# A change to a kernel

A Trainium2 kernel in raw Bass. Each change is traced through the code before it is run; then its result is given, and at the end why.

## The inputs

From the reference program:

~~~python
D_MODEL = 2048
BATCH = 1
SEQ = 256
DEPTH = 2
DEC_BATCH = 8
DEC_SEQ = 1
PAST_LEN = 256
PAGE_SIZE = 128
HS = 64
D_A = D_MODEL // 2
H_A = D_A // HS
R_W = 64
R_A = 64
R_V = 32
GN_EPS = 64e-5
HD = 64
D_B = D_MODEL // 2
H_B = D_B // HD
G_KV = 4
R_Q = H_B // G_KV
KV_W = G_KV * HD
CMP_LEN = 32
CMP_STRIDE = 16
CMP_HID = 128
SEL_LEN = 64
N_TOP = 16
WIN = 512
Q_BLOCK = 32
NUM_BUCKETS = 32
MAX_DIST = 128
SCALE = HD ** -0.5
A_COLS = 4 * D_A + R_W + R_A
B_COLS = 2 * D_B + 6 * KV_W + 3 * H_B
IN_COLS = A_COLS + B_COLS + 2 * D_MODEL
ALPHA = (2 * DEPTH) ** 0.25
BETA = (8 * DEPTH) ** -0.25
LN_EPS = 1e-5
NEG = -1e30
kernel_name = 'hybrid_rwkv7_nsa_decoder_step'
~~~

The reference program's inputs, by name, type and shape:

~~~text
x_prompt: float32 [1, 256, 2048]
x_sample: float32 [8, 1, 2048]
cache_kv: float32 [2, 20, 128, 4, 4, 64]
cache_win_kv: float32 [2, 8, 256, 2, 4, 64]
state_wkv: float32 [2, 8, 16, 64, 64]
state_shift: float32 [2, 8, 4224]
page_table: int32 [8, 2]
w_in: float32 [2, 2048, 11952]
mu_shift: float32 [2, 4224]
rw_w0: float32 [2, 1024]
rw_w2: float32 [2, 64, 1024]
rw_a0: float32 [2, 1024]
rw_a2: float32 [2, 64, 1024]
rw_kk: float32 [2, 1024]
rw_ka: float32 [2, 1024]
rw_rk: float32 [2, 16, 64]
rw_gn_g: float32 [2, 1024]
rw_gn_b: float32 [2, 1024]
rw_v0: float32 [1, 1024]
rw_v1: float32 [1, 1024, 32]
rw_v2: float32 [1, 32, 1024]
cmp_w1: float32 [2, 2, 2048, 128]
cmp_b1: float32 [2, 2, 128]
cmp_w2: float32 [2, 2, 128, 64]
cmp_b2: float32 [2, 2, 64]
rel_bias: float32 [32, 16]
w_up_a: float32 [2, 1024, 2048]
w_up_b: float32 [2, 1024, 2048]
w_out: float32 [2, 2048, 2048]
ln_g: float32 [2, 2048]
ln_b: float32 [2, 2048]
~~~

## The kernel

This version passes the check below. Parts that the changes do not touch are left out, as marked.

~~~python
import math
from contextlib import ExitStack
import numpy as np
import concourse.bass as bass
from concourse import mybir
F32 = mybir.dt.float32
I32 = mybir.dt.int32
ALU = mybir.AluOpType
ACT = mybir.ActivationFunctionType
AX = mybir.AxisListType
P = 128
D = 2048
KT = D // P
SEQ, NB = 256, 8
T = SEQ + NB
DEPTH = 2
HD = 64
NG, NH = 4, 16
R0, K0, V0, LO, Z0 = 0, 8, 16, 24, 25
Q0, KV0, GL, ZB0 = 33, 41, 53, 54
A_TILES = 33
H_TILES = 62
C = 64
NCH = SEQ // C
NPAIR = 8
NQUAD = NPAIR // 2
LEVELS = 5
NBLK = 15
NSQ = NB + 1
CMP_N = 2 * NSQ * 16
UNITS = 8
KEYS = SEQ + 1
A_COLS = 4224
GL_COL = 6784
TAIL_COL = GL_COL + 48
NEG = -1e30
ALPHA = (2 * DEPTH) ** 0.25
LN_EPS, GN_EPS = 1e-5, 64e-5
DECAY = -math.exp(-0.5)
SCALE = HD ** -0.5
MU, PW0, PA0, PKK, PKA, PRK, PGG, PGB, PV0 = 0, 33, 41, 49, 57, 65, 73, 81, 89
LNG, LNB, CB1, B2K = 97, 113, 129, 131
N_PAR = 132
OM, W0H, A0H, V0H, KA1 = 0, 33, 41, 49, 57
N_DER = 66
EPS = 65
HEAD = 12
SPLIT = 12
SPLIT_LAST = 10
IDENT, ONES, BLOCK = 0, 1, 2
N_MATS = 3
SMALL_C = N_MATS * P
STRICT, INCL, LV0, EYE, LV0T = 0, 1, 2, 8, 9
N_SMALL = 10
SCAN_C = SMALL_C + N_SMALL * C
SEL_W = 98 + P
SELT_C = SCAN_C + SEQ + 2 + SEL_W
MASK_C = SELT_C + 2 * P
N_CONST = MASK_C + NB
TILES = ([("lo", LO)] + [("kv", KV0 + i) for i in range(8, 12)] + [("gl", GL)] + [("q", Q0 + i) for i in range(8)]
         + [("zb", ZB0 + i) for i in range(8)] + [("gb", i) for i in range(16)] + [("ga", i) for i in range(8)])
N_TILES = len(TILES)
EARLY = 20
MAIN = ([("v", V0 + i) for i in range(8)] + [("k", K0 + i) for i in range(8)] + [("r", R0 + i) for i in range(8)]
        + [("z", Z0 + i) for i in range(8)] + [("kv", KV0 + i) for i in range(8)])
MAINS = len(MAIN) // 2
K_PAIR, R_PAIR, KV_PAIR = 4, 8, 16
NORM_PAIR = 10
LAST_ODD, EVENS = MAINS - 1 - MAINS % 2, (MAINS + 1) // 2
PAIRED = [("ga", i) for i in range(8, 16)] + [("up", i // 2 + i % 2 * 8) for i in range(16)] + [("out", i) for i in range(16)]
GATES, UPS, PAIRS = 4, 8, 8
OUTS = GATES + UPS
BOTH = OUTS + PAIRS
HALF = T // 2
BLK = KT // 2
QK = BLK // 2
PRODUCTS = 7
UNITS_OF_PAIR = PRODUCTS * BLK
HEAD_AT, HVAR_AT = 28, 48
X_PARTS = [0, 2, 4, 8, 12]
FIRST = {}
for number, (kind, _) in enumerate(TILES):
    FIRST.setdefault(kind, number)
GB_AT = [*range(V0, V0 + 9), KV0 + 6, KV0 + 7, KV0 + 10, KV0 + 11, GL, KV0, KV0 + 1]
BEHIND = {"low": 16, "bon": 4, "a1": 11, "tok": 7}
# ... lines 86 to 89 left out
BEHIND_MIX = {"v0": 4, "v1": 4, "v2": 4, "v3": 4, "vec": 101, "mu": 5, "mu2": 3, "sq": 0, "var": 10, "gbc": 5, "bc2": 5,
# ... lines 91 to 100 left out
    for L in range(DEPTH):
# ... lines 102 to 112 left out
UPTO = plan()
def bucket(d):
    if d < 16:
        return max(d, 0)
    return min(31, 16 + int(math.log(d / 16) / math.log(8) * 16 + 1e-9))
def constants():
# ... lines 119 to 125 left out
    scan = np.tile((np.arange(SEQ) % C != 0)[None], (P, 1))
# ... lines 127 to 133 left out
    def __init__(self, sem, rounds):
        self.sem, self.value, self.passed, self.names = sem, {}, [0], []
        for it, names in enumerate(rounds):
            for name in names.split():
                self.names.append((it, name))
                self.value[it, name] = len(self.names)
            self.passed.append(len(self.names))
        self.k = 0
    def done(self, ins, it, name):
        assert self.names[self.k] == (it, name), ((it, name), self.names[self.k])
        self.k += 1
        ins.then_inc(self.sem, 1)
def hybrid_trunk(nc, ins, outs):
# ... lines 147 to 149 left out
    with ExitStack() as ctx:
        def sb(name, shape, dt=F32):
            return ctx.enter_context(nc.sbuf_tensor(name, shape, dt))
        def sem(name):
            return ctx.enter_context(nc.semaphore(name))
        XT = sb("XT", [P, KT, T])
        H = sb("H", [P, H_TILES, T])
        WT = sb("WT", [P, 2, KT, P])
        CM = sb("CM", [P, N_CONST])
        PICK = sb("PICK", [48, 96])
        TOEP = sb("TOEP", [P, NH, 2 * P])
        BS = sb("BS", [P, KEYS + NBLK])
        PT = sb("PT", [P, DEPTH, N_PAR])
        PD = sb("PD", [P, DEPTH, N_DER])
        SHT = sb("SHT", [P, DEPTH, A_TILES, NB])
        SHO = sb("SHO", [P, A_TILES, NB + 1])
        VF = sb("VF", [P, 8, T])
        VT = sb("VT", [P, 3, 4 * P])
        GT = sb("GT", [P, 2, 48])
        GS = sb("GS", [P, 3, NB])
        KCT = sb("KCT", [P, 2, NSQ * NBLK])
        KNVC = sb("KNVC", [P, NSQ * 4 * HD])
        KN = KNVC[:, 0:8 * T].rearrange("p (t n) -> p t n", n=T)
        VC = KNVC[:, 0:8 * HD].rearrange("p (i n) -> p i n", n=4 * HD)
# ... lines 174 to 177 left out
        PAGES = sb("PAGES", [1, 2 * NB], I32)
        ARENA_N = 11860
        ARENA = sb("ARENA", [P, ARENA_N])
        used = [0]
        def fresh():
            used[0] = 0
        def take(rows, *shape):
            n = int(np.prod(shape))
            a = ARENA[0:rows, used[0]:used[0] + n]
            used[0] += n
            assert used[0] <= ARENA_N, used
            if len(shape) == 2:
                a = a.rearrange("p (a b) -> p a b", b=shape[1])
            if len(shape) == 3:
                a = a.rearrange("p (a b c) -> p a b c", b=shape[1], c=shape[2])
            return a
        PB = ctx.enter_context(nc.psum_tensor("PB", [P, 8, 512], F32))
        def cm(i, n=1):
            return CM[:, i * P:(i + n) * P]
        def small(i, n=1):
            return CM[:, SMALL_C + i * C:SMALL_C + (i + n) * C]
        SCAN = CM[:, SCAN_C:SCAN_C + SEQ]
        ROWOK = CM[:, SCAN_C + SEQ:SCAN_C + SEQ + 1]
        ident = cm(IDENT)
        def to_row(k):
            at = SELT_C - SEL_W + 98 - 2 * (k // 4)
            return slice(32 * (k % 4), 32 * (k % 4) + 32), CM[:, at:at + 32]
        def from_row(k):
            j, v = k % 4, k // 4
            return slice(32 * j, 32 * j + 32), CM[32 * j:32 * j + 32, SELT_C + v * P:SELT_C + v * P + P]
        MASK = CM[:, MASK_C:MASK_C + NB]
        fresh()
        TLO, VV1, SQ = take(P, T), take(P, T), take(P, 8, T)
        RN = take(P, T)
        used[0] -= 9 * T
        AR = take(P, 2 * NCH, 2 * C).rearrange("p q (x n) -> p q x n", x=2)
        BT, KTT, VS, GP = take(P, 2, SEQ), take(P, 2, SEQ), take(P, 2, T), take(P, 2 * NCH, C + 1)
        ST = take(P, 4, C).rearrange("p (i w) n -> p i w n", w=2)
        at_chunks = used[0]
        TH, AV = (take(P, 2 * n, T).rearrange("p (i w) n -> p i w n", w=2) for n in (3, 2))
        LW, CS, GI = take(P, 2, T), take(P, 2, SEQ), take(P, 2, SEQ)
        TMP, BB, KP, RK = (take(P, 2, T) for _ in range(4))
        KF = RK
        used[0] = at_chunks + 6528
        SV = take(P, 6, C)
        YL = [VT[:, j, :].rearrange("p (q n) -> p q n", n=C) for j in range(3)] + [take(P, 2 * NCH, C)]
# ... lines 224 to 226 left out
        XX, YY, LM = take(P, 4 * NCH, C), take(P, 2 * NCH, C), take(P, 2 * NCH, C)
        TOK = take(P, 6, NCH * C).rearrange("p (i w) (c n) -> p i w c n", w=2, n=C)
        LT = take(P, 2 * NCH, C)
        RS, US, STD = take(P, 2, C), take(P, 2, C), take(P, 2, C)
# ... lines 231 to 234 left out
        CTX = take(P, NSQ * 2, 8, NG * 8)
# ... lines 236 to 240 left out
        HX, HY, HT = take(P, 2, 270), take(P, 2, 270), take(P, 2, 270)
        fresh()
        SS = [(take(P, 4, P), take(P, 4, 2 * P)) for _ in range(3)]
        PTS, PCT, VCP = take(P, 2, 2, 3 * P), take(P, NG, SEQ), take(P, 4 * HD)
        SCA = ARENA[:, used[0] - 2816:used[0] - 1792].rearrange("p (g t r n) -> p g t r n", t=2, r=4, n=32)
        NMC, RSC, CGC = (take(P, 2, NG, 4) for _ in range(3))
        NM, RSM, CG = ([take(P, 2, 4) for _ in range(3)] for _ in range(3))
# ... lines 248 to 251 left out
        KTS = [a.rearrange("p (m r t n) -> p m r t n", r=2, t=2, n=KEYS) for a in slots]
        SVS = [a[:, 0:NB // 2 * 1024].rearrange("p (m i n) -> p m i n", i=4, n=256) for a in slots]
        fresh()
        TZB = take(P, 8, T)
        used[0] = slot
        QZ = take(P, NB * 2, 32).rearrange("p (b t) n -> p b t n", t=2)
        SAS, SCS, SNEW = take(P, 2, KEYS), take(P, 16), take(P, 2, NB)
        NMS, RSS, RRS, CGS, GSR = (take(P, 3) for _ in range(5))
        GSM = take(P, 3, NB)
        PTZ = take(P, 4 * NB, 32).rearrange("p (i b) n -> p i b n", b=NB)
        PCZ, PNT, OS = take(P, NB, 32), take(NB, 2, P), take(P, 256)
        assert used[0] <= at_att
        fresh()
        LSQ = H[:, V0:V0 + KT, :]
        LST, LSUM = take(P, T), take(P, T)
        LMA, LDA, LDQ, LVA = (take(P, T) for _ in range(4))
        at_last = used[0]
        take(P, T + 2)
        FT = take(P, 2, T + 2)
# ... lines 271 to 273 left out
        PW = [[block_of(queries, 0), block_of(queries, BLK * P), block_of(KNVC, 0), block_of(KNVC, BLK * P)],
              [WT[:, 0, 0:BLK, :], WT[:, 0, BLK:KT, :], WT[:, 1, 0:BLK, :], WT[:, 1, BLK:KT, :]]]
        spare = flat(H[:, ZB0:ZB0 + 8, :])
        MW = [[block_of(queries, 0), block_of(queries, BLK * P), block_of(spare, 0), block_of(spare, BLK * P)], PW[1]]
        UWA = [queries[:, 0:KT * P].rearrange("p (h n) -> p h n", h=2), WT[:, 0].rearrange("p (h k) n -> p h (k n)", h=2)]
        UWB = [KNVC[:, 0:KT * P].rearrange("p (h n) -> p h n", h=2), WT[:, 1].rearrange("p (h k) n -> p h (k n)", h=2)]
        at_up = ARENA_N - 4 * BLK * HALF
        UT = ARENA[:, at_up:ARENA_N].rearrange("p (i k n) -> p i k n", i=4, n=HALF)
        OT = ARENA[:, at_up - 4 * BLK * HALF:at_up].rearrange("p (i k n) -> p i k n", i=4, n=HALF)
        MT = OT
        assert used[0] <= at_up - 4 * BLK * HALF
        XGS = ARENA[:, at_up:at_up + (KT - 1) * (T + 2)].rearrange("p (k n) -> p k n", n=T + 2)
        XGL = ARENA[:, at_last:at_last + T + 2]
        scaled_x = lambda k, n=T + 2: XGS[:, k, 0:n] if k < KT - 1 else XGL[:, 0:n]
        OS1, OS3, OS2, OS4 = (block_of(flat(TOEP), i * BLK * P) for i in range(4))
        FA, FB = flat(VT)[:, 0:2 * T], flat(VT)[:, 2 * T:4 * T]
        FM = [FA, FB]
        FU = [flat(VT)[:, 4 * T + h * HALF:4 * T + (h + 1) * HALF] for h in range(2)]
# ... lines 292 to 307 left out
        S = {}
        def steps(phase, rounds, **engines):
            for e, names in engines.items():
                S[phase + "_" + e] = Steps(sem(phase + "_" + e), [names(i) if callable(names) else names for i in range(rounds)])
# ... lines 312 to 314 left out
        steps("par", 1, v="om half ka eps")
        steps("low", DEPTH, v=" ".join(f"kk{i}" for i in range(8)) + " max rs kn kn2", a=lambda L: " ".join(f"sq{i}" for i in range(8)) + " lo" + (" vv" if L else "") + " sqrt", t=lambda L: ("vv " if L else "") + "ss bc bc2")
        steps("rw", DEPTH * NQUAD,
              t="low bon a1 tok " + " ".join(f"y{j} z{j}" for j in lv) + " " + " ".join(f"r{c} u{c} s{c} o{c}" for c in ch),
              a="th exp sv lt tok " + " ".join(f"y{j}" + (" tokb" if j == 1 else "") for j in lv) + " " + " ".join(f"r{c} u{c}" for c in ch),
              v=lambda it: ("lw one gate cum kb kf kp rk at rt bt kt " + ("vd vg vm " if it >= NQUAD else "") + "bon g40 g41 x0 x1 x2 lm1 "
                            + " ".join(f"lm{j + 1} z{j}" for j in range(1, LEVELS)) + f" z{LEVELS} st " + " ".join(f"d{c} s{c} o{c}" for c in ch)))
        steps("yl", DEPTH, p="zero")
        steps("mix", DEPTH, a="half tanh gates pick", t="v0 v1 v2 v3 gates pick", v="gl gate")
        steps("mixv", DEPTH, a="v0 v1 v2 v3")
        steps("rs", DEPTH, t="vec y", v="vec " + " ".join(f"m1{h} sa{h} w{h} m2{h} s1{h} m3{h} s2{h} m4{h} y{h}" for h in range(2)) + " y2 out")
        steps("gn", DEPTH, t="mu mu2 var bc bc2", v="yc yc2 eps rs yn yn2 aff bon sz out", a="sq sq2 tanh sqrt")
        steps("cm", DEPTH * 2, a="ctx th", t="h out", v="x0 x x2 x3 x4 g out")
        steps("cb", DEPTH, t="sc pt", v="zero add max sub sum rc cg ok ps", a="exp pt")
        steps("sc", DEPTH * UNITS, t="s0 s1 s", v="add max", a="exp")
        steps("pv", DEPTH * UNITS, t="pt0 pt1 o", v="rc cg ps", a="pt0 pt1")
        steps("po", DEPTH * UNITS, v="o")
# ... lines 332 to 337 left out
        steps("gp", DEPTH * GATES, t="st1 st2 st3 st4p st4", v="f11 v y fin", a="c d u tanh")
        steps("gt", DEPTH, v="t1 t3 t2 t4")
        steps("ut", DEPTH, v="t1a t3a t2a t4a t1b t3b t2b t4b")
        steps("up", DEPTH * UPS, t="st1a st1b st2a st2b st3 p4a st4a p4b st4b", v="f11a f11b va vb ya yb fa fb ga gb sum",
              a="ca cb da db ua ub")
        steps("xa", DEPTH, a="scale")
        steps("xg", DEPTH - 1, a=" ".join(f"x{k}" for k in range(KT)))
        steps("ft", DEPTH - 1, a="t0 t1", v="mean c0 n0 lo whole c1 n1")
        steps("op", DEPTH * PAIRS, t="st1 st2 st3 st4p st4", v="a11 d1 a22 d2 a21 b22 d3")
        steps("os", DEPTH * BOTH, v="s2 s4", p=lambda it: "s1 s3" if it % BOTH else "s3 s1")
        steps("ot", DEPTH, v="t1a t3a t2a t4a t1b t3b t2b t4b t1c t3c t2c t4c t1d t3d t2d t4d")
        sums_and_heads = " ".join(f"sum{i}" for i in range(1, HEAD)) + " hm hc0 sum12 sum13 hc1 hc2 ycb0 ycb1 d e "
        steps("ln", DEPTH, t="head hvar mu var",
              v=lambda L: sums_and_heads + ("yca0 yca1 rs yn0 yn1 yn2 yca2 yn3 yn4 " + " ".join(f"aff{i}" for i in range(SPLIT, KT)) if L + 1 < DEPTH
                                            else "mean yca0 yca1 rs yn0 yn1 yn2 yn4 " + " ".join(f"aff{i}" for i in (*range(12, KT), *range(SPLIT_LAST, 12)))),
              a=lambda L: "hq0 hq1 hq2 hv sq0 sq1 sqrt " + " ".join(f"aff{i}" for i in range(SPLIT if L + 1 < DEPTH else SPLIT_LAST)),
              p=lambda L: "" if L + 1 < DEPTH else "yca1 yca2 yn3")
        parts = [(0, 1), (1, 4), (4, 8), (8, 12), (12, 16)]
        stores = [(0, 3), (3, 6), (6, 8), (12, 16), (8, 10), (10, 12)]
        def step(key, it, name):
            return S[key].sem, S[key].value[it, name]
        def on(eng, key, it, name):
            eng.wait_ge(*step(key, it, name))
        def before(eng, key, it):
            if S[key].passed[it]:
                eng.wait_ge(S[key].sem, S[key].passed[it])
        def mark(key, it, ins, name):
            S[key].done(ins, it, name)
        def parts_of(a, j):
            return a.rearrange("p (b two m) -> p b two m", two=2, m=2 ** j)
        def left(a, j):
            return parts_of(a, j)[:, :, 0, :]
        def right(a, j):
            return parts_of(a, j)[:, :, 1, :]
        def packed_half(a, j):
            return a.rearrange("p (b m) -> p b m", m=2 ** j)
        def projected(eng, L, kind, i=0):
            if kind == "r":
                eng.wait_ge(*step("mm_v", L * MAINS + R_PAIR + i // 2, "mix" + "ab"[i % 2]))
                return
            if kind == "kv" and i < 8:
                eng.wait_ge(*step("mp_a", L * MAINS + KV_PAIR + i // 2, "om"))
                return
            n = L * N_TILES + FIRST[kind] + (i - 8 if kind == "kv" else i)
            eng.wait_ge(tile_out[n % 2], n // 2 + 1)
        def all_projected(eng, L, kind, i):
            n = L * N_TILES + FIRST[kind] + i
            eng.wait_ge(tile_out[n % 2], n // 2 + 1)
            eng.wait_ge(tile_out[1 - n % 2], (n - 1) // 2 + 1)
        def pairs_in_slots(mains, boths):
            return mains * (MAINS // 2) + boths * (BOTH // 2)
        def loads_of_slot(L, i, u):
            return u + 1 + pairs_in_slots(L + (i > 1), L)
        def main_loaded(eng, L, m, b):
            if m % 2:
                before_it = L * N_TILES // 2 + 1 + pairs_in_slots(L, L)
                eng.wait_ge(w_in_slot[b // 2][b % 2], 16 * (before_it + m // 2 + 1))
            else:
                eng.wait_ge(w_in_main[b], 16 * (L * EVENS + m // 2 + 1))
        def pair_step(L, g, name):
            if g < GATES:
                return step("gp_t", L * GATES + g, name)
            if g < OUTS:
                return step("up_t", L * UPS + g - GATES, {"st2": "st2b", "st3": "st3", "st4": "st4b"}[name])
            return step("op_t", L * PAIRS + g - OUTS, name)
        def pair_loaded(eng, L, g, b):
            if g % 2:
                eng.wait_ge(w_in_slot[b // 2][b % 2], 16 * ((L + 1) * N_TILES // 2 + pairs_in_slots(L + 1, L) + g // 2 + 1))
            else:
                eng.wait_ge(w_in_pair[b], 16 * (L * BOTH // 2 + g // 2 + 1))
        def a_tile(L, kind, t):
            return VF[:, t - V0, :] if kind == "v" and L == 0 else H[:, t, :]
        block = ctx.enter_context(nc.Block())
        @block.sync
        def _(sp):
            def load_x(q):
                i, j = X_PARTS[q], (X_PARTS + [KT])[q + 1]
                sp.dma_start(XT[:, i:j, :], x_t[:, i:j, :]).then_inc(d_x[q], 16)
            def load_quarter(q):
                for s in range(2):
                    sp.dma_start(WT[:, s, 4 * q:4 * q + 4, :], w_all[0, s, :, 4 * q:4 * q + 4, :]).then_inc(w_first[s][q], 16)
            def load_block(L, g, b):
                done = w_in_slot[b // 2][b % 2] if g % 2 else w_in_pair[b]
                sp.dma_start(PW[g % 2][b], w_all[L, N_TILES + 2 * MAINS + 2 * g + b // 2, :, BLK * (b % 2):BLK * (b % 2) + BLK, :]).then_inc(done, 16)
            def load_main(L, m, b):
                done = w_in_slot[b // 2][b % 2] if m % 2 else w_in_main[b]
                sp.dma_start(MW[m % 2][b], w_all[L, N_TILES + 2 * m + b // 2, :, BLK * (b % 2):BLK * (b % 2) + BLK, :]).then_inc(done, 16)
# ... lines 425 to 495 left out
            for n in range(2, DEPTH * N_TILES):
# ... lines 497 to 512 left out
                elif i == 2:
                    load_mains(L)
                    sp.wait_ge(*step("mp_t", last, "st1"))
                    sp.wait_ge(*step("ms_p", last, "s3"))
                    sp.wait_ge(*step("ms_v", last, "s4"))
                elif i == 3:
                    sp.wait_ge(*step("mp_t", last, "st4p"))
                elif i > 3:
                    sp.wait_ge(tile_done[s], u)
# ... lines 522 to 524 left out
            for i, j in stores:
                if j <= SPLIT_LAST:
                    sp.wait_ge(*step("ln_a", DEPTH - 1, f"aff{j - 1}"))
                else:
                    sp.wait_ge(*step("ln_v", DEPTH - 1, f"aff{j - 1}"))
                sp.dma_start(y_t[:, i:j, :], XT[:, i:j, :]).then_inc(st_y, 16)
            sp.wait_ge(st_y, 16 * len(stores))
        @block.gpsimd
        def _(po):
            def dma(out, in_, s):
                po.dma_start(out, in_).then_inc(s, 16)
# ... lines 536 to 566 left out
            for L in range(DEPTH):
# ... lines 568 to 592 left out
                def load_pages(kd):
                    for b in range(NB):
                        for pg in range(2):
                            page = po.value_load(PAGES[0:1, b * 2 + pg:b * 2 + pg + 1], min_val=0, max_val=n_phys - 1)
                            dma(CTX[:, 2 * b + pg, :, :], c_cmp[L, page, kd], d_page)
# ... lines 598 to 611 left out
                def load_keys(b):
                    slot = KTS[b % 2][:, b // 2]
                    for pg in range(2):
                        page = po.value_load(PAGES[0:1, b * 2 + pg:b * 2 + pg + 1], min_val=0, max_val=n_phys - 1)
                        dma(slot[:, 0, :, pg * P:pg * P + P], c_sel[L, page, :, 0:2, :], d_att[b % 2])
                    dma(slot[:, 1, :, 0:SEQ], c_win[L, b, :, 0:2, :], d_att[b % 2])
# ... lines 618 to 636 left out
                for g in range(1, BOTH):
# ... lines 638 to 645 left out
                        two = lambda a: a.rearrange("p (h k) n -> p h (k n)", h=2)
                        mark("os_p", L * BOTH + g, add(two(OS1), half(wb, 0), half(wb, 1), ALU.add), "s1")
                        pair_loaded(po, L, g, 0)
                        pair_loaded(po, L, g, 1)
                        mark("os_p", L * BOTH + g, add(two(OS3), half(wa, 0), half(wb, 0), ALU.subtract), "s3")
                    else:
                        mark("os_p", L * BOTH + g, add(OS1, w[2], w[3], ALU.add), "s1")
                        pair_loaded(po, L, g, 0)
                        mark("os_p", L * BOTH + g, add(OS3, w[0], w[2], ALU.subtract), "s3")
            last = DEPTH - 1
            spread = lambda a, n: a.unsqueeze(1).broadcast_to([P, n, T])
            po.wait_ge(*step("ln_v", last, "mean"))
            for i, j, name in ((6, 8, "yca1"), (8, 12, "yca2")):
                mark("ln_p", last, add(XT[:, i:j, :], XT[:, i:j, :], spread(LMA[:, :], j - i), ALU.subtract), name)
            po.wait_ge(*step("ln_p", last, "yca2"))
            po.wait_ge(*step("ln_v", last, "rs"))
            mark("ln_p", last, add(XT[:, 8:12, :], XT[:, 8:12, :], spread(LST[:, :], 4), ALU.mult), "yn3")
            po.wait_ge(st_shift, DEPTH * 16)
            po.wait_ge(st_kv, DEPTH * 16)
            po.wait_ge(st_win, DEPTH * NPAIR * 16)
            po.wait_ge(st_wkv, DEPTH * NPAIR * 16)
            po.wait_ge(st_swkv, DEPTH * 32)
        @block.tensor
        def _(pe):
            mm, tr = nc.tensor.matmul, nc.tensor.transpose
            at = [0]
            def transpose(out, in_):
                return tr(out, in_, ident[0:in_.shape[0], 0:in_.shape[0]])
            def project(*place):
                while at[0] < UPTO[place]:
                    n, k = divmod(at[0], KT)
# ... lines 677 to 693 left out
            def two_tiles():
                for k in range(KT):
                    if k in X_PARTS:
                        pe.wait_ge(d_x[X_PARTS.index(k)], 16)
                    for s in range(2):
                        if k % 4 == 0:
                            pe.wait_ge(w_first[s][k // 4], 16)
                        ins = mm(PB[:, 6 + s, 0:T], WT[:, s, k, :], XT[:, k, :], start=k == 0, stop=k == KT - 1)
                        if k == KT - 1:
                            ins.then_inc(tile_done[s], 1)
                at[0] += 2 * KT
# ... lines 705 to 717 left out
            def main_pair(L, m):
# ... lines 719 to 723 left out
                if m > 1:
                    pe.wait_ge(*step("mp_v", it - 2, "fin"))
                elif m and L:
                    pe.wait_ge(*step("ft_a", L - 1, "t1"))
                main_loaded(pe, L, m, 0)
                for k in range(BLK):
                    if L and m == 0:
                        pe.wait_ge(*step("ln_a", L - 1, f"aff{k}"))
                    mm(a, w[0][:, k, :], XT[:, k, t0], start=k == 0, stop=k == BLK - 1)
                main_loaded(pe, L, m, 1)
                for k in range(BLK):
                    if L and m == 0:
                        pe.wait_ge(*step("ln_a" if BLK + k < SPLIT else "ln_v", L - 1, f"aff{BLK + k}"))
                    ins = mm(b, w[1][:, k, :], XT[:, BLK + k, t0], start=False, stop=k == BLK - 1, skip_group_check=True)
                mark("mp_t", it, ins, "st1")
# ... lines 739 to 904 left out
            def keep_busy(x, bank, n):
                for _ in range(n):
                    mm(PB[:, bank, 0:T], x[:, 0:P], x, start=True, stop=True)
# ... lines 908 to 911 left out
            for L in range(DEPTH):
                if L == 0:
                    two_tiles()
                for m in range(MAINS):
                    main_pair(L, m)
                    if m == NORM_PAIR:
# ... lines 918 to 928 left out
                        mark("low_t", L, ins, "ss")
                pe.wait_ge(*step("low_v", L, "rs"))
                pe.wait_ge(*step("mp_v", L * MAINS + MAINS - 1, "fin"))
                for k in range(6):
# ... lines 933 to 943 left out
                    def wait(*pairs):
                        for key, name in pairs:
                            pe.wait_ge(*step(key, it, name))
# ... lines 947 to 993 left out
                    def beside(j, q, ra):
                        w, c = divmod(q, NCH)
                        k = (2 * w + 1) * NCH + c
                        hm = home(w, ra)
                        if j == 1:
                            return mm(PB[hm, 1 + w, q * C:q * C + C], BT[ra, w, c * C:c * C + C], small(EYE)[ra], start=True, stop=True)
                        weights = {2: G4[hm, k, 0, :], 3: TOK[hm, 0, 1 - w, c, :], 4: TOK[hm, 2, w, c, :]}[j]
                        x = G4[hm, k, 1, :] if j == 3 else TOK[hm, 0, 1 - w, c, :]
                        to, bank = {2: (hm, 1 + w), 3: (hm, 3), 4: (ra, 2 - w)}[j]
                        first = {2: c == 0, 3: q == 0, 4: False}[j]
                        return mm(PB[to, bank, q * C:q * C + C], weights, x, start=first, stop=True, skip_group_check=True)
# ... lines 1005 to 1114 left out
                project(L, "var")
                pe.wait_ge(*step("gn_v", L, "rs"))
                for k in range(6):
                    rows, sel = from_row(k)
                    ins = mm(PB[:, k, 0:T], sel, GNR[rows, :], start=True, stop=True)
                mark("gn_t", L, ins, "bc")
                project(L, "gbc")
                pe.wait_ge(*step("gn_v", L, "yn"))
                for k in range(6, 8):
                    rows, sel = from_row(k)
# ... lines 1125 to 1156 left out
                def half(e):
                    return slice(e * HD, e * HD + HD)
# ... lines 1159 to 1292 left out
                out_pair(L, PAIRS - 2, 0, HEAD_AT)
                pe.wait_ge(*step("ln_v", L, f"sum{HEAD - 1}"))
                mark("ln_t", L, mm(PB[:, 2, 0:T], cm(ONES), LSUM[:, :], start=True, stop=True), "head")
                out_pair(L, PAIRS - 2, HEAD_AT, UNITS_OF_PAIR)
                out_pair(L, PAIRS - 1, 0, HVAR_AT)
                for k in range(HEAD):
                    pe.wait_ge(*step("ln_a", L, f"hq{k // 4}"))
                    rows = slice(32 * (k % 4), 32 * (k % 4) + 32)
                    ins = mm(PB[rows, 3, 0:T], cm(ONES)[:, 0:32], LSQ[:, k, :], start=k < 4, stop=k >= HEAD - 4)
# ... lines 1302 to 1304 left out
                if more:
                    scaled_tile(L + 1, 0, 0, 2)
                pe.wait_ge(*step("ln_a", L, "hv"))
                mm(PB[:, 1, 0:T], cm(ONES), LVA[:, :], start=True, stop=False)
                pe.wait_ge(*step("ln_v", L, f"sum{KT - 3}"))
                mm(PB[:, 0, 0:T], cm(ONES), LSUM[:, :], start=True, stop=False)
                pe.wait_ge(*step("op_v", (L + 1) * PAIRS - 1, "d3"))
# ... lines 1312 to 1317 left out
                for k in range(HEAD, KT):
                    pe.wait_ge(*step("ln_a", L, f"sq{(k - HEAD) // 2}"))
                    mm(PB[:, 1, 0:T], cm(ONES), LSQ[:, k, :], start=False, stop=False)
                pe.wait_ge(*step("ln_v", L, "e"))
                mark("ln_t", L, mm(PB[:, 1, 0:T], ident, LDQ[:, :], start=False, stop=True), "var")
                if more:
# ... lines 1324 to 1326 left out
        def _(sc):
            act = nc.scalar.activation
            at = [0]
            def copy(out, in_):
                return act(out, in_, ACT.Copy)
            def square(L, i):
                sc.wait_ge(*step("mm_v", L * MAINS + K_PAIR + i // 2, "mix" + "ab"[i % 2]))
                mark("low_a", L, act(SQ[:, i, :], H[:, K0 + i, :], ACT.Square, scale=PT[:, L, PKK + i:PKK + i + 1]), f"sq{i}")
# ... lines 1335 to 1360 left out
            for L in range(DEPTH):
# ... lines 1362 to 1402 left out
                    def wait(*pairs):
                        for key, name in pairs:
                            sc.wait_ge(*step(key, it, name))
# ... lines 1406 to 1470 left out
                def stage_rows(kd):
                    for g in range(NG):
                        tile = H[(g % 2) * HD:(g % 2) * HD + HD, KV0 + 2 * kd + g // 2, 0:SEQ].rearrange(
                            "p (a i j two) -> p two a j i", two=2, j=8, i=8)
                        for par in range(2):
                            ins = copy(CTX[par * HD:par * HD + HD, 2 * NB:2 * NSQ, :, 8 * g:8 * g + 8], tile[:, par])
                    mark("cm_a", L * 2 + kd, ins, "ctx")
# ... lines 1478 to 1519 left out
                def exponentials(u):
                    it = L * UNITS + u
                    sc.wait_ge(*step("sc_v", it, "max"))
                    for t in range(2):
                        for i in range(4):
                            x = SS[u % 3][t][:, i, :]
                            ins = act(x, x, ACT.Exp, bias=NM[u % 3][:, t, i:i + 1], accum_out=RSM[u % 3][:, t, i:i + 1])
                    mark("sc_a", it, ins, "exp")
# ... lines 1528 to 1535 left out
                for u in range(UNITS):
# ... lines 1537 to 1541 left out
                    for e in range(2):
                        sc.wait_ge(*step("pv_t", it, f"pt{e}"))
                        if e == 0 and u:
                            sc.wait_ge(*step("pv_t", it - 1, "o"))
                        mark("pv_a", it, copy(PTS[:, e], PB[:, 3:5, 0:3 * P]), f"pt{e}")
                        take_out(L, f"pt{e}{u}")
                    take_out(L, f"o{u}")
                def load_window_values(odd):
                    sc.wait_ge(*step("as_t", L, f"sc{odd}"))
                    for m in range(NB // 2):
                        sc.dma_start(SVS[odd][:, m, 2:4, :], c_win[L, 2 * m + odd, :, 2:4, :]).then_inc(d_win[odd], 16)
# ... lines 1553 to 1610 left out
                def scaled_pair(j):
                    if L + 1 == DEPTH:
                        return
                    sc.wait_ge(*step("op_v", L * PAIRS + j, "d3"))
                    if j == 0:
                        for i, col in enumerate((LNG, LNB)):
                            copy(XGS[:, :, T + i], PT[:, L, col:col + KT - 1])
                            copy(XGL[:, T + i:T + i + 1], PT[:, L, col + KT - 1:col + KT])
                    for k in (2 * j, 2 * j + 1):
                        mark("xg_a", L, act(scaled_x(k, T), XT[:, k, :], ACT.Copy, scale=PT[:, L, LNG + k:LNG + k + 1]), f"x{k}")
                for j in range(PAIRS - 2):
                    scaled_pair(j)
                for q in range(3):
                    if q == 1:
                        scaled_pair(PAIRS - 2)
                    sc.wait_ge(*step("ln_v", L, f"hc{q}"))
                    x = LSQ[:, 4 * q:4 * q + 4, :]
                    mark("ln_a", L, act(x, x, ACT.Square), f"hq{q}")
                sc.wait_ge(*step("ln_t", L, "hvar"))
                mark("ln_a", L, act(LVA[:, :], PB[:, 3, 0:T], ACT.Copy, scale=1.0 / 32), "hv")
                scaled_pair(PAIRS - 1)
                for q in range(2):
                    i = HEAD + 2 * q
                    sc.wait_ge(*step("ln_v", L, f"ycb{q}"))
                    mark("ln_a", L, act(LSQ[:, i:i + 2, :], XT[:, i:i + 2, :], ACT.Square), f"sq{q}")
                sc.wait_ge(*step("ln_t", L, "var"))
                mark("ln_a", L, act(LST[:, :], PB[:, 1, 0:T], ACT.Sqrt, bias=PD[:, L, EPS:EPS + 1], scale=1.0 / D), "sqrt")
                more = L + 1 < DEPTH
                split = SPLIT if more else SPLIT_LAST
                for q, (i, j) in enumerate(parts):
                    if i < split:
                        sc.wait_ge(*step("ln_v" if more or q < 3 else "ln_p", L, f"yn{q}"))
                    for t in range(i, min(j, split)):
                        mark("ln_a", L, act(XT[:, t, :], XT[:, t, :], ACT.Identity, scale=PT[:, L, LNG + t:LNG + t + 1],
                                            bias=PT[:, L, LNB + t:LNB + t + 1]), f"aff{t}")
        @block.vector
        def _(ve):
            tt, ts, stt = nc.vector.tensor_tensor, nc.vector.tensor_scalar, nc.vector.scalar_tensor_tensor
            cp, red, recip = nc.vector.tensor_copy, nc.vector.tensor_reduce, nc.vector.reciprocal
            at, mixed = [0], [0]
            def spread(a, *shape):
                return a.broadcast_to(list(shape))
            def mix(*place):
                while (at[0] + 1) * KT <= UPTO[place]:
                    n = at[0]
# ... lines 1656 to 1658 left out
                    at[0] += 1
                    if kind != "lo" or L:
                        continue
                    mixed[0] += 1
# ... lines 1663 to 1668 left out
            def first_tile(L, s):
                def v(name, ins):
                    mark("ft_v", L - 1, ins, name)
                    ve.wait_ge(*step("ft_v", L - 1, name))
# ... lines 1673 to 1677 left out
                v(f"c{s}", stt(y, LMA[:, :], gain, y, ALU.mult, ALU.add))
                v(f"n{s}", tt(y, y, LST[:, :], ALU.mult))
                if kind == "kv":
                    ts(H[:, t, :], y, shift, None, ALU.add).then_inc(tile_out[s], 1)
# ... lines 1682 to 1688 left out
            def main_mix(L, m):
                f = FM[m % 2]
                ve.wait_ge(*step("mp_a", L * MAINS + m, "om"))
                for i in range(2):
                    kind, t = MAIN[2 * m + i]
                    x = f[:, i * T:i * T + T]
                    mu = PT[:, L, MU + t:MU + t + 1]
                    dest = a_tile(L, kind, t)
                    cp(SHO[:, t, :], x[:, SEQ - 1:T])
                    stt(dest[:, 1:SEQ], x[:, 0:SEQ - 1], mu, dest[:, 1:SEQ], ALU.mult, ALU.add)
                    mark("mm_v", L * MAINS + m, stt(dest[:, SEQ:T], SHT[:, L, t, :], mu, dest[:, SEQ:T], ALU.mult, ALU.add), "mix" + "ab"[i])
# ... lines 1700 to 1712 left out
            def main_tokens(L):
                low, high = XT[:, 0:BLK, :], XT[:, BLK:KT, :]
                t1, t2, t3, t4 = (MT[:, x] for x in range(4))
                mark("mt_v", L, tt(t1, low[:, :, HALF:T], low[:, :, 0:HALF], ALU.subtract), "t1")
                mark("mt_v", L, tt(t3, high[:, :, HALF:T], low[:, :, HALF:T], ALU.subtract), "t3")
                ve.wait_ge(*step("mt_v", L, "t1"))
                mark("mt_v", L, tt(t2, high[:, :, HALF:T], t1, ALU.subtract), "t2")
                ve.wait_ge(*step("mt_v", L, "t2"))
                mark("mt_v", L, tt(t4, high[:, :, 0:HALF], t2, ALU.subtract), "t4")
            def main_pairs(L):
                for m in range(MAINS):
# ... lines 1724 to 1730 left out
                    if m == NORM_PAIR + 3:
                        ve.wait_ge(*step("low_a", L, "sqrt"))
                        mark("low_v", L, recip(RN[:, :], RN[:, :]), "rs")
                    if 0 < m <= KV_PAIR:
                        main_mix(L, m - 1)
                    ve.wait_ge(*step("mp_a", it, "d"))
                    mark("mp_v", it, tt(f[:, T + HALF:2 * T], f[:, T + HALF:2 * T], second[:, HALF:T], ALU.add), "v")
                    if L and m < 2:
                        first_tile(L, m)
                    if K_PAIR < m <= R_PAIR:
                        ve.wait_ge(*step("mm_v", it - 1, "mixb"))
                        if m == K_PAIR + 1 and L:
                            ve.wait_ge(*step("as_t", L - 1, "o"))
                        for k in range(2 * (m - 1 - K_PAIR), 2 * (m - K_PAIR)):
# ... lines 1745 to 1749 left out
                    mark("mp_v", it, tt(f[:, HALF:HALF + T].rearrange("p (a n) -> p a n", n=HALF),
                                        second[:, 0:T].rearrange("p (a n) -> p a n", n=HALF),
                                        spread(FU[m % 2].unsqueeze(1), P, 2, HALF), ALU.add), "fin")
                    if m + 1 < MAINS:
                        main_sums(L, m + 1)
# ... lines 1755 to 1761 left out
            for L in range(DEPTH):
                def own(key, name):
                    ve.wait_ge(*step(key, L, name))
                if L:
                    ve.wait_ge(st_shift, 16 * L)
                if L:
                    ve.wait_ge(*step("ln_a", L - 1, f"aff{SPLIT - 1}"))
                    ve.wait_ge(*step("ln_v", L - 1, f"aff{KT - 1}"))
                else:
                    for q in range(len(X_PARTS)):
# ... lines 1772 to 1785 left out
                    def wait(*names):
                        for n in names:
                            key, name = n if isinstance(n, tuple) else ("rw_v", n)
                            ve.wait_ge(*step(key, it, name))
                    def v(name, ins):
                        mark("rw_v", it, ins, name)
                    def par(col, w):
                        return PT[:, L, col + hp + w:col + hp + w + 1]
# ... lines 1794 to 1974 left out
                    def wait2(*pairs):
                        for key, name in pairs:
                            ve.wait_ge(*step(key, ik, name))
# ... lines 1978 to 2055 left out
                def taken(u):
                    it = L * UNITS + u
                    ve.wait_ge(*step("pv_t", it, "o"))
                    mark("po_v", it, cp(H[:, Q0 + u, 0:SEQ], PB[:, 5, (u % 2) * 256:(u % 2) * 256 + 256]), "o")
# ... lines 2060 to 2135 left out
                def fourth_sum(g):
                    ve.wait_ge(*step("os_v", L * BOTH + g, "s2"))
                    pair_loaded(ve, L, g, 1)
                    if g:
                        ve.wait_ge(*pair_step(L, g - 1, "st4"))
                    if GATES <= g < OUTS:
                        ins = tt(halves(OS4), UWA[g % 2][:, :, QK * P:BLK * P], halves(OS2), ALU.subtract)
                    else:
                        ins = tt(OS4, PW[g % 2][1], OS2, ALU.subtract)
                    mark("os_v", L * BOTH + g, ins, "s4")
# ... lines 2146 to 2155 left out
                def up_tokens(h):
                    name = "ab"[h]
                    own("gn_v" if h == 0 else "zb_v", "out")
                    base = (Z0, ZB0)[h]
                    low, high = H[:, base:base + QK, :], H[:, base + QK:base + BLK, :]
                    t1, t2, t3, t4 = (UT[:, x, QK * h:QK * h + QK, :] for x in range(4))
                    mark("ut_v", L, tt(t1, low[:, :, HALF:T], low[:, :, 0:HALF], ALU.subtract), "t1" + name)
                    mark("ut_v", L, tt(t3, high[:, :, HALF:T], low[:, :, HALF:T], ALU.subtract), "t3" + name)
                    own("ut_v", "t1" + name)
                    mark("ut_v", L, tt(t2, high[:, :, HALF:T], t1, ALU.subtract), "t2" + name)
                    own("ut_v", "t2" + name)
                    mark("ut_v", L, tt(t4, high[:, :, 0:HALF], t2, ALU.subtract), "t4" + name)
# ... lines 2168 to 2181 left out
                for g in range(GATES):
# ... lines 2183 to 2194 left out
                    mark("gp_v", it, tt(f[:, HALF:HALF + T].rearrange("p (a n) -> p a n", n=HALF),
                                        second[:, 0:T].rearrange("p (a n) -> p a n", n=HALF),
                                        spread(FU[g % 2].unsqueeze(1), P, 2, HALF), ALU.add), "fin")
                    second_sum(g + 1)
                    fourth_sum(g + 1)
                for g in range(UPS):
# ... lines 2201 to 2203 left out
                    for h in range(2):
                        ve.wait_ge(*step("up_a", it, "c" + "ab"[h]))
                        mark("up_v", it, tt(f[h][:, 0:HALF], f[h][:, 0:HALF], first[h][:, HALF:T], ALU.add), "f11" + "ab"[h])
                    if g and g % 2 == 0:
                        out_tokens(g // 2 - 1)
                    for h in range(2):
# ... lines 2210 to 2215 left out
                    for h in range(2):
                        name = "ab"[h]
                        ve.wait_ge(*step("up_t", it, "st4" + name))
                        mark("up_v", it, tt(f[h][:, HALF:HALF + T].rearrange("p (a n) -> p a n", n=HALF),
                                            second[h][:, 0:T].rearrange("p (a n) -> p a n", n=HALF),
                                            spread(FU[h].unsqueeze(1), P, 2, HALF), ALU.add), "f" + name)
                        if g + 1 == UPS:
                            continue
# ... lines 2224 to 2242 left out
                for j in range(PAIRS):
# ... lines 2244 to 2247 left out
                    def centre_head(q):
                        mark("ln_v", L, tt(LSQ[:, 4 * q:4 * q + 4, :], XT[:, 4 * q:4 * q + 4, :], spread(LMA[:, :].unsqueeze(1), P, 4, T),
                                           ALU.subtract), f"hc{q}")
                    ve.wait_ge(*step("op_t", it, "st1"))
# ... lines 2252 to 2254 left out
                    for t in (2 * j - 2, 2 * j - 1):
                        if t > 0:
                            if t == 1:
                                ve.wait_ge(*step("op_v", it - 1, "d3"))
                            elif t > 2 or j > 1:
                                own("ln_v", f"sum{t - 1}")
                            if t == HEAD:
                                own("ln_t", "head")
                            mark("ln_v", L, tt(LSUM[:, :], XT[:, 0, :] if t == 1 else LSUM[:, :], XT[:, t, :], ALU.add), f"sum{t}")
                    if j == PAIRS - 1:
                        centre_head(1)
# ... lines 2266 to 2269 left out
                    if j == PAIRS - 2:
                        own("ln_t", "head")
                        mark("ln_v", L, ts(LMA[:, :], PB[:, 2, 0:T], 1.0 / (HEAD * P), None, ALU.mult), "hm")
                        own("ln_v", "hm")
                        centre_head(0)
                    if j == PAIRS - 1:
# ... lines 2276 to 2281 left out
                    mark("op_v", it, tt(x12_21.rearrange("p (a n) -> p a n", n=HALF), x12_21.rearrange("p (a n) -> p a n", n=HALF),
                                        spread(first[:, 0:HALF].unsqueeze(1), P, 2, HALF), ALU.add), "d3")
                    if j + 1 < PAIRS:
                        second_sum(OUTS + j + 1)
# ... lines 2286 to 2288 left out
                def centred(i, n, name):
                    x = XT[:, i:i + n, :]
                    mark("ln_v", L, stt(x, spread(PB[:, 0:1, 0:T], P, n, T), -1.0 / D, x, ALU.mult, ALU.add), name)
                for q in range(2):
                    if L + 1 < DEPTH:
                        ve.wait_ge(*step("xg_a", L, f"x{HEAD + 2 * q + 1}"))
                    centred(HEAD + 2 * q, 2, f"ycb{q}")
                mark("ln_v", L, stt(LDA[:, :], PB[:, 0, 0:T], -1.0 / D, LMA[:, :], ALU.mult, ALU.add), "d")
                own("ln_v", "d")
                mark("ln_v", L, stt(LDQ[:, :], LDA[:, :], HEAD * P, LDA[:, :], ALU.mult, ALU.mult), "e")
                more = L + 1 < DEPTH
                if more:
                    for q in range(2):
                        centred(4 * q, 4, f"yca{q}")
                else:
                    own("ln_v", "e")
                    mark("ln_v", L, ts(LMA[:, :], PB[:, 0, 0:T], 1.0 / D, None, ALU.mult), "mean")
                    centred(0, 4, "yca0")
                    centred(4, 2, "yca1")
                own("ln_a", "sqrt")
                mark("ln_v", L, recip(LST[:, :], LST[:, :]), "rs")
                own("ln_v", "rs")
                for q, (i, j) in enumerate(parts):
                    x = XT[:, i:j, :]
                    if q == 2 and not more:
                        own("ln_p", "yca1")
                    if q == 3:
                        if not more:
                            continue
                        centred(8, 4, "yca2")
                        own("ln_v", "yca2")
                    mark("ln_v", L, tt(x, x, spread(LST[:, :].unsqueeze(1), P, j - i, T), ALU.mult), f"yn{q}")
                own("ln_v", "yn4")
                for t in range(SPLIT, KT) if more else (*range(12, KT), *range(SPLIT_LAST, 12)):
                    if not more and t == SPLIT_LAST:
                        own("ln_p", "yn3")
                    mark("ln_v", L, ts(XT[:, t, :], XT[:, t, :], PT[:, L, LNG + t:LNG + t + 1], PT[:, L, LNB + t:LNB + t + 1],
                                       ALU.mult, ALU.add), f"aff{t}")
def packed(i):
    c, f = np.ascontiguousarray, np.float32
    out = {}
    x = np.concatenate([i["x_prompt"].reshape(SEQ, D), i["x_sample"].reshape(NB, D)], 0)
    out["x_t"] = c(x.T.reshape(KT, P, T).transpose(1, 0, 2))
    w = np.zeros((DEPTH, N_TILES + len(MAIN) + len(PAIRED), P, KT, P), f)
    w_in = i["w_in"].reshape(DEPTH, KT, P, -1)
    heads = lambda a: a.reshape(*a.shape[:-1], 2, 2, 4, HD).swapaxes(-3, -2).reshape(a.shape)
    w_q, w_zb = heads(w_in[..., Q0 * P:Q0 * P + 8 * P]), heads(w_in[..., TAIL_COL:TAIL_COL + 8 * P])
# ... lines 2336 to 2365 left out
    out["v2w"] = c(np.tile(i["rw_v2"][0], (4, 1)))
# ... lines 2367 to 2375 left out
    out["bs"] = c(np.tile(i["rel_bias"][np.array(far)].T, (NB, 1)))
# ... lines 2377 to 2415 left out
OUTPUTS = [(P, KT, T), (DEPTH, P, 12, T), (DEPTH, NB, P, 4, 256), (DEPTH, NPAIR, P, C), (DEPTH, P, A_TILES, NB + 1),
           (DEPTH, P, C, C)]
def kernel(**inputs):
# ... lines 2419 to 2423 left out
    for name, a in packed({k: _np.asarray(v) for k, v in inputs.items()}).items():
        arrays[f"in_{name}"] = a
        ins.append(nc.dram_tensor(f"in_{name}", a.shape, mybir.dt.from_np(a.dtype), kind="ExternalInput").ap())
    for i, shape in enumerate(OUTPUTS):
        outs.append(nc.dram_tensor(f"out_{i}", shape, F32, kind="ExternalOutput").ap())
# ... lines 2429 to 2432 left out
~~~

## The check

Each version is built for the chip and then run in the instruction-level simulator with its race detector on. The run must end, and the outputs must be finite and agree with the reference within bounds. A version can fail by a data race, a semaphore race, a deadlock, NaN or inf, wrong values, a read of memory that it has not written, or a refusal by the build. The simulator fills memory that was never written with NaN and refuses most reads of bytes that still belong to an earlier tile.

## Change 1, to the kernel above

~~~diff
--- before.py
+++ after.py
@@ -350,7 +350,7 @@
         steps("ln", DEPTH, t="head hvar mu var",
               v=lambda L: sums_and_heads + ("yca0 yca1 rs yn0 yn1 yn2 yca2 yn3 yn4 " + " ".join(f"aff{i}" for i in range(SPLIT, KT)) if L + 1 < DEPTH
                                             else "mean yca0 yca1 rs yn0 yn1 yn2 yn4 " + " ".join(f"aff{i}" for i in (*range(12, KT), *range(SPLIT_LAST, 12)))),
-              a=lambda L: "hq0 hq1 hq2 hv sq0 sq1 sqrt " + " ".join(f"aff{i}" for i in range(SPLIT if L + 1 < DEPTH else SPLIT_LAST)),
+              a=lambda L: "hq0 hq1 hq2 hv sq0 sq1 sqrt " + ("" if L + 1 < DEPTH else "rs ") + " ".join(f"aff{i}" for i in range(SPLIT if L + 1 < DEPTH else SPLIT_LAST)),
               p=lambda L: "" if L + 1 < DEPTH else "yca1 yca2 yn3")
         parts = [(0, 1), (1, 4), (4, 8), (8, 12), (12, 16)]
         stores = [(0, 3), (3, 6), (6, 8), (12, 16), (8, 10), (10, 12)]
@@ -658,7 +658,7 @@
             for i, j, name in ((6, 8, "yca1"), (8, 12, "yca2")):
                 mark("ln_p", last, add(XT[:, i:j, :], XT[:, i:j, :], spread(LMA[:, :], j - i), ALU.subtract), name)
             po.wait_ge(*step("ln_p", last, "yca2"))
-            po.wait_ge(*step("ln_v", last, "rs"))
+            po.wait_ge(*step("ln_v", last, "yn0"))
             mark("ln_p", last, add(XT[:, 8:12, :], XT[:, 8:12, :], spread(LST[:, :], 4), ALU.mult), "yn3")
             po.wait_ge(st_shift, DEPTH * 16)
             po.wait_ge(st_kv, DEPTH * 16)
@@ -1637,6 +1637,9 @@
                 mark("ln_a", L, act(LST[:, :], PB[:, 1, 0:T], ACT.Sqrt, bias=PD[:, L, EPS:EPS + 1], scale=1.0 / D), "sqrt")
                 more = L + 1 < DEPTH
                 split = SPLIT if more else SPLIT_LAST
+                if not more:
+                    sc.wait_ge(*step("ln_v", L, "rs"))
+                    mark("ln_a", L, copy(PB[:, 2, 0:T], LST[:, :]), "rs")
                 for q, (i, j) in enumerate(parts):
                     if i < split:
                         sc.wait_ge(*step("ln_v" if more or q < 3 else "ln_p", L, f"yn{q}"))
@@ -2310,6 +2313,9 @@
                 own("ln_v", "rs")
                 for q, (i, j) in enumerate(parts):
                     x = XT[:, i:j, :]
+                    root = LST[:, :] if more or q == 0 else PB[:, 2, 0:T]
+                    if q == 1 and not more:
+                        own("ln_a", "rs")
                     if q == 2 and not more:
                         own("ln_p", "yca1")
                     if q == 3:
@@ -2317,7 +2323,7 @@
                             continue
                         centred(8, 4, "yca2")
                         own("ln_v", "yca2")
-                    mark("ln_v", L, tt(x, x, spread(LST[:, :].unsqueeze(1), P, j - i, T), ALU.mult), f"yn{q}")
+                    mark("ln_v", L, tt(x, x, spread(root.unsqueeze(1), P, j - i, T), ALU.mult), f"yn{q}")
                 own("ln_v", "yn4")
                 for t in range(SPLIT, KT) if more else (*range(12, KT), *range(SPLIT_LAST, 12)):
                     if not more and t == SPLIT_LAST:
~~~

### Trace

1. The hunks, in order.
- Steps list: `ln_a` gains "rs" after "sqrt" in the last layer, L=1.
- GpSimd: the wait before its "yn3" moves from `ln_v` "rs" to `ln_v` "yn0".
- ScalarE, L=1: waits on `ln_v` "rs", copies `LST` to `PB[:, 2, 0:T]`, marks `ln_a` "rs".
- VectorE: `root` is `LST` for L=0 or q=0, otherwise PSUM bank 2; `own("ln_a", "rs")` at q=1.
- VectorE: the "yn{q}" multiply reads `root`.

2. Do the semaphore values stay consistent? `ln_a` round 0 has 7 + 12 = 19 names. In round 1, hq0..sqrt are 20..26, rs is 27, aff0..aff9 are 28..37. ScalarE marks sqrt, rs, aff0 in that order, so the assert in `Steps.done` holds. The printed waits take their values by name, so the store waits on aff2, aff5, aff7, aff9 shift along with the list. For L=0 the list is unchanged and `root` is `LST` on every trip.

3. Is there a cycle at L=1? ScalarE "sqrt" feeds VectorE `recip` "rs". ScalarE waits for that and copies. VectorE runs yn0 and then waits for `ln_a` 27, which needs only `ln_v` "rs". GpSimd waits for yn0, marked before that VectorE wait. At q=2 VectorE needs `ln_p` "yca1", marked before GpSimd's yn0 wait. ScalarE's later waits on yn0, yn1, yn2 and `ln_p` yn3 come after the copy. Every wait has an earlier producer.

4. `LST`: `recip(LST, LST)` is the last writer. The copy waits for its mark. yn0 follows `own("ln_v", "rs")`. GpSimd waits for a later count on the same semaphore, so its read also follows the reciprocal. After "rs" there are only reads of `LST`.

5. Are the operands legal? The copy writes 264 fp32, 1056 bytes, inside a 2 KiB bank. The Trainium skill's page "PSUM — Partial Sum Buffer" allows ScalarE writes of 4-byte dtypes and one PSUM tensor input per VectorE instruction. The multiply has `x` in SBUF and `root` in PSUM. `root.unsqueeze(1)` gives [128, 1, 264], broadcast to [128, 3, 264] at q=1 and [128, 4, 264] at q=2 and q=4; q=3 is skipped. GpSimd still reads `LST` in SBUF.

6. Is bank 2 idle when ScalarE writes it? Its printed users are the "head" matmul and VectorE's "hm" read. "hm" precedes "rs" on `ln_v`, and `own("ln_v", "hm")` confirms its completion. For TensorE, the copy follows `sc.wait_ge(*step("ln_t", L, "var"))`. The Trainium skill's page "TensorE: Matmul & The Clock Gate" states that matmuls start and end in program order, so every matmul before "var" is complete. The printed code after "var" sits under `if more:`, which is false at L=1.

out_pair, scaled_tile and the rest of the VectorE pair loop are partly left out. VectorE reads in that loop precede the last "d3", and TensorE waits for that "d3" before "var".

7. Do two engines meet in a bank? That same PSUM page says any two engines on one bank and quadrant collide. During the copy, VectorE can run only yn0, on `XT[:, 0:1]` and `LST`, both SBUF. Its bank 2 reads at q=1, 2 and 4 follow `own("ln_a", "rs")`, an increment attached to the copy itself. ScalarE's aff instructions afterwards touch only `XT` and `PT`. Bank 0 reads in `centred` and the bank 1 read in "sqrt" involve other banks.

8. Is any ordering on `XT` lost? VectorE's centring "yca0", "yca1", "ycb0" and "ycb1" all come before "rs" on `ln_v`, and `own("ln_v", "rs")` remains. Part q=2, tiles 4..8, overlaps GpSimd's 6..8, closed by `own("ln_p", "yca1")`. GpSimd's yn3 on tiles 8..12 keeps its wait on "yca2", and its second wait is only later than before. ScalarE's neighbours of the copy are "sqrt", ordered through the reciprocal, and aff0, which still waits for yn0.

9. Values: an fp32 Copy moves all 128 partitions and 264 columns, exactly the extent read back. The written-bits concern matmul accumulation, and no printed matmul uses bank 2 after the copy. The multiplier equals `LST`.

10. Weighing: no printed line gives a fault. The riskiest new access is ScalarE's write to bank 2 against TensorE's earlier writes and VectorE's reads. It is closed by the "var" wait and `sc.wait_ge(*step("ln_v", L, "rs"))` before it, and by `own("ln_a", "rs")` after it. The version is expected to pass.

Verdict before the run: it passes the check (chance of passing: 91 in 100).

### Result

The version passed the check. It also gave the right result on a Trainium2 chip.

## Why change 1 passed

A near version failed with a data race:

~~~text
PsumBankConflict: PSUM bank conflict (core 0): Activation READ(PB) and the earlier DVE READ(PB) both use PSUM bank 2, partitions 0-31, and nothing orders them: the earlier instruction is DVE instruction #1879 and engine Activation is only synchronized with DVE instructions through #1875.
Prior Instruction I-21999 : DVE TensorTensor out=[dt.float32@XT_set+3168:[[4224, 128], [1, 1056]]] in=[dt.float32@XT_set+3168:[[4224, 128], [1, 1056]], dt.float32@PB_set+1024:[[4096, 128], [0, 4], [1, 264]]] op=AluOpType.mult  update:S[ln_v]++1
[cut]
~~~

From that version to this one:

~~~diff
--- before.py
+++ after.py
@@ -659,5 +659,5 @@
                 mark("ln_p", last, add(XT[:, i:j, :], XT[:, i:j, :], spread(LMA[:, :], j - i), ALU.subtract), name)
             po.wait_ge(*step("ln_p", last, "yca2"))
-            po.wait_ge(*step("ln_a", last, "rs"))
+            po.wait_ge(*step("ln_v", last, "yn0"))
             mark("ln_p", last, add(XT[:, 8:12, :], XT[:, 8:12, :], spread(LST[:, :], 4), ALU.mult), "yn3")
             po.wait_ge(st_shift, DEPTH * 16)
@@ -1640,5 +1640,5 @@
                 if not more:
                     sc.wait_ge(*step("ln_v", L, "rs"))
-                    mark("ln_a", L, copy(LST[:, :], PB[:, 2, 0:T]), "rs")
+                    mark("ln_a", L, copy(PB[:, 2, 0:T], LST[:, :]), "rs")
                 for q, (i, j) in enumerate(parts):
                     if i < split:
@@ -2310,9 +2310,11 @@
                     centred(4, 2, "yca1")
                 own("ln_a", "sqrt")
-                root = LST[:, :] if more else PB[:, 2, 0:T]
-                mark("ln_v", L, recip(root, LST[:, :]), "rs")
+                mark("ln_v", L, recip(LST[:, :], LST[:, :]), "rs")
                 own("ln_v", "rs")
                 for q, (i, j) in enumerate(parts):
                     x = XT[:, i:j, :]
+                    root = LST[:, :] if more or q == 0 else PB[:, 2, 0:T]
+                    if q == 1 and not more:
+                        own("ln_a", "rs")
                     if q == 2 and not more:
                         own("ln_p", "yca1")
~~~

The risk is PSUM bank 2 in the last layer, where ScalarE and VectorE now both touch it. The rule is stated by the Trainium skill's page "PSUM — Partial Sum Buffer": two engines on one bank and quadrant collide, reads against reads included. The message applies the same rule.

In the near version VectorE ran `recip(root, LST[:, :])` into bank 2, and ScalarE ran `copy(LST[:, :], PB[:, 2, 0:T])` after waiting only for `ln_v` "rs". VectorE went on to its "yn" multiplies from bank 2 without waiting for the copy. The message names that pair: an Activation read against a DVE multiply. That multiply writes `XT` at offset 3168 = 12 × 264, 1056 = 4 × 264 elements, and reads `PB` at offset 1024 = 2 × 512. This is "yn4". Activation was synchronized through #1875, four instructions before #1879, which matches "rs" followed by yn0, yn1, yn2, yn4.

Here ScalarE's one new access to PSUM is the write `copy(PB[:, 2, 0:T], LST[:, :])`. Two lines keep VectorE off the bank during it. `root = LST[:, :] if more or q == 0` leaves "yn0" in SBUF, and `own("ln_a", "rs")` at q=1 holds yn1, yn2 and yn4 until the copy completes. The waits on "var" and `ln_v` "rs" put earlier TensorE and VectorE accesses before the copy.

The trace in hindsight. Step 7 decided it: during the copy VectorE can run only "yn0" on SBUF operands, and its bank 2 reads follow `own("ln_a", "rs")`. That is the ordering the near version lacked. One sentence of step 6 is false: the "head" matmul and the "hm" read are not the only printed users of bank 2. The matmuls in `beside` (banks `1 + w` and `2 - w`) and the "bc" matmuls `mm(PB[:, k, 0:T], sel, GNR[rows, :], ...)` for `k in range(6)` write it too. They come before "var" on TensorE, so the step's conclusion stands. Step 6 rested partly on left-out lines: out_pair, scaled_tile and part of the VectorE pair loop. The pass settles for the checker that nothing there meets the copy in bank 2. The run also settles that the build accepts a broadcast PSUM input to the multiply.

To carry over. When a change puts a value in PSUM that ScalarE and VectorE both touch, list every access of each engine to that bank, reads included. Check that waits on completion marks separate them in both directions, not only producer before consumer.
